# A change to a kernel

A Trainium2 kernel in raw Bass. Each change is traced through the code before it is run; then its result is given, and at the end why.

## The inputs

From the reference program:

~~~python
D_MODEL = 1024
BATCH = 1
SEQ = 256
DEPTH = 2
HEAD_DIM = 64
CHUNK = 64
FOX_HEADS = 4
FOX_BLOCK = 128
GLA_HEADS = 4
GLA_LOWRANK = 16
GLA_TAU = 16.0
RET_HEADS = 4
ROPE_THETA = 10000.0
SSD_HEADS = 8
SSD_GROUPS = 2
SSD_STATE = 64
SSD_CONV = 4
SSD_INNER = SSD_HEADS * HEAD_DIM
SSD_CONV_CH = SSD_INNER + 2 * SSD_GROUPS * SSD_STATE
FOX_W = FOX_HEADS * HEAD_DIM
GLA_W = GLA_HEADS * HEAD_DIM
RET_W = RET_HEADS * HEAD_DIM
N_BRANCH = 4
FFN_HIDDEN = ((8 * D_MODEL + 3 * 256 - 1) // (3 * 256)) * 256
NORM_EPS = 1e-6
IN_SPLITS = (FOX_W, FOX_W, FOX_W, FOX_HEADS,
             GLA_W, GLA_W, GLA_W, GLA_LOWRANK, GLA_W,
             RET_W, RET_W, RET_W, RET_W,
             SSD_INNER, SSD_CONV_CH, SSD_HEADS,
             N_BRANCH * D_MODEL)
N_IN = sum(IN_SPLITS)
N_BRANCHES = 4
BRANCH_WIDTH = D_MODEL // N_BRANCHES
MOBA_HEADS = 4
MOBA_HEAD_DIM = BRANCH_WIDTH // MOBA_HEADS
MOBA_BLOCK = 256
MOBA_TOPK = 3
Q_BLOCK = 128
CONV_WIDTH = 3
DIFF_HEADS = 4
def setup_inputs(seed=0):
    out = dict(first_inputs(seed))
    for name, value in second_inputs(seed + 1).items():
        if name != "x":
            out[name + "_2"] = value
    return out
def setup_inputs(seed=0):
    import zlib
    import numpy as np
    out = dict(_drawn_inputs(seed))
    spreads = {}
    factors = {'fox_qn': 3.825,
     'fox_kn': 5.695,
     'gla_norm': 2.858,
     'ret_norm': 2.851,
     'ssd_conv_b': 3.059,
     'diff_lambda_2': 2.89,
     'ssd_norm': 2.985,
     'diff_subln_g_2': 3.668,
     'pool_scale_2': 2.999,
     'ffn_norm_g_2': 2.861}
    for name, (base, spread) in spreads.items():
        noise = np.random.default_rng([zlib.crc32(name.encode()), seed]).standard_normal(out[name].shape)
        drawn = base * np.exp(spread * noise) if base else spread * noise
        out[name] = jnp.asarray(drawn.astype(out[name].dtype))
    for name, factor in factors.items():
        out[name] = (out[name] * factor).astype(out[name].dtype)
    return out
~~~

## The kernel

This version passes the check below. Parts that the changes do not touch are left out, as marked.

~~~python
import math
from contextlib import ExitStack
import numpy as np
import concourse.bass as bass
from concourse import mybir
F32 = mybir.dt.float32
F32R = mybir.dt.float32r
I32 = mybir.dt.int32
U32 = mybir.dt.uint32
ALU = mybir.AluOpType
ACT = mybir.ActivationFunctionType
AX = mybir.AxisListType.X
P = 128
D = 1024
S = 256
KT = D // P
NT = S // P
L1 = 2
# ... lines 19 to 22 left out
NE = 8
# ... lines 24 to 26 left out
RAW = 6
# ... lines 28 to 33 left out
W1SMALL = [(1540, 16), (768, 4), (4116, 8)]
# ... lines 35 to 37 left out
def constants():
    a = np.arange(P)
    j, t = a[:, None], a[None, :]
    parts = [
        ("triu", (j <= t) * 1.0),
        ("ones", np.ones((P, P))),
        ("after", (j > t) * 1.0),
        ("trimid", (j <= t) * 1.0 - (j <= 63) * 1.0),
        ("clamp", np.concatenate([(j <= t) * BIG, np.full((P, P), BIG), (j <= t) * BIG], 1)),
        ("negmask", (t > j) * NEG),
        ("rel", np.concatenate([np.where(t >= j, t - j, 1e30), P + t - j], 1)),
        ("flip", (j + t == P - 1) * 1.0),
        ("half", (j // 64 == np.arange(2)[None]) * 1.0),
        ("halfs", (j // 64 == np.arange(2)[None]) * 0.125),
        ("quarter", (j // 32 == np.arange(4)[None]) * 32 ** -0.5),
        ("experts", np.zeros((P, 1)) + np.arange(NE)[None]),
        ("countdown", np.zeros((P, 1)) + NE - np.arange(NE)[None]),
        ("slots", np.zeros((P, 1)) + np.arange(P)[None]),
        ("freq", np.zeros((P, 1)) + (np.float32(10000.0) ** (-np.arange(32, dtype=np.float32) / np.float32(32)))[None]),
    ]
    at = 0
    for name, m in parts:
        CST[name] = (at, m.shape[1])
        at += m.shape[1]
    return np.concatenate([m.astype(np.float32) for _, m in parts], 1)
def identity():
    return np.eye(P, dtype=np.float32)
def bias_buckets():
    d = 255 - np.arange(384)
    n = np.maximum(d, 0)
    nf = np.maximum(n, 16).astype(np.float32)
    large = 16 + (np.log(nf / np.float32(16)) / np.float32(math.log(8.0)) * np.float32(16)).astype(np.int32)
    bucket = np.where(n < 16, n, np.minimum(large, 31))
    return np.concatenate([(bucket[None] == np.arange(32)[:, None]) * 1.0, (d < 0)[None] * NEG], 0).astype(np.float32)
def pool_matrices():
    s, t = np.arange(S)[:, None], np.arange(S)[None]
    out = []
    for w in (2, 4, 8, 16):
        m = ((s <= t) & (s > t - w)) / np.minimum(t + 1, w) - (s == t)
# ... lines 77 to 82 stand in the diff
    6: [("fs0", [0]), ("fs1", [1])], 7: [("fs2", [2]), ("fs3", [3])],
    8: [("ft0", [0]), ("ft1", [1])], 9: [("ft2", [2]), ("ft3", [3])],
    10: [("fy", [0])], 11: [("gt", [1, 2, 3])],
# ... lines 86 to 97 left out
def program(nc, a, out, stop=99):
    ctx = ExitStack()
    with ctx:
        ctx.enter_context(nc.allow_non_contiguous_dma("small parameters"))
# ... lines 102 to 105 left out
        top = [base + (-base) % 64]
        def sb(name, shape, dtype=F32, at=None):
            size = int(np.prod(shape[1:])) * 4
            if at is None:
                at = top[0]
                top[0] += size + (-size) % 32
                assert top[0] <= base + room, (name, top[0] - base, room)
            return nc.alloc_sbuf_tensor_at(name, shape, dtype, offset=at)
        ring_at = top[0]
        raw = sb("raw", [P, RAW, 2048])
        lo = sb("w_lo", [P, RAW, 2048], F32R, at=ring_at)
# ... lines 117 to 120 left out
        u_at = top[0]
        u = sb("u", [P, NT, 4096])
        g_at = top[0]
# ... lines 124 to 132 left out
        hrow = sb("hrow", [P, NT, D], at=g_at)
        rope_t = sb("rope_t", [P, 3, NT, 8, 32], at=g_at + 8192)
        sq = sb("sq", [P, NT, 512], at=g_at + 16384)
        fgain = sb("fgain", [P, D], at=g_at + 16384)
        NC = max(v[0] + v[1] for v in CST.values())
        cst = sb("cst", [P, NC])
        def C(name, lo_=0, n=None):
# ... lines 140 to 156 stand in the diff
        gw2 = sb("gw2", [16, L1, 256])
        rot = sb("rot", [P, 2, NT, 32])
        narT = sb("narT", [28, S])
        z = sb("z", [P, NT, 268])
        dtv = sb("dtv", [P, NT, 8])
        E_at = top[0]
        E = sb("E", [P, 6, 256])
        zlog = sb("zlog", [P, NT, 268], at=E_at)
        tg = sb("tg", [P, NT, 256], at=g_at + 28672)
        ysq = sb("ysq", [P, NT, 256], at=g_at + 30720)
        ctanh = sb("ctanh", [P, 2, S], at=g_at + 14336)
# ... lines 168 to 172 left out
        kE_at = top[0]
# ... lines 174 to 176 left out
        type1_end = top[0]
        top[0] = type1_at
        router = sb("router", [P, KT, NE])
        router_hi = sb("router_hi", [P, KT, NE], F32R)
        router_lo = sb("router_lo", [P, KT, NE], F32R)
        wgrp = sb("wgrp", [64, L1, 4, 64])
        biasT = sb("biasT", [P, 8, S])
        poolw = sb("poolw", [P, 4, 384])
        p2_at = top[0]
# ... lines 186 to 189 left out
        type2_end = top[0]
        top[0] = max(type1_end, type2_end)
        ybT = sb("ybT", [P, 2, S], at=u_at + 4 * 2560)
        plT = sb("plT", [64, 4, S], at=u_at + 4 * 2560 + 2048)
        onehot = sb("onehot", [33, 384], at=g_at + 20480)
# ... lines 195 to 201 stand in the diff
        gate8 = sb("gate8", [P, NT, 8], at=u_at + 15360)
        m8 = sb("m8", [P, NT, 8], at=u_at + 15424)
        i8 = sb("i8", [P, NT, 8], U32, at=u_at + 15488)
# ... lines 205 to 214 left out
        moe_sq = sb("moe_sq", [P, NT, D], at=g_at + 20480)
        jobs_f = sb("jobs_f", [P, 4], at=u_at + 16384)
        jobs_i = sb("jobs_i", [P, 4], I32, at=u_at + 16448)
        if top[0] > base + room:
# ... lines 219 to 222 left out
        def sem(name):
            return ctx.enter_context(nc.semaphore(name))
        full = [sem(f"bank_full{i}") for i in range(8)]
        free = [sem(f"bank_free{i}") for i in range(8)]
        raw_full = [sem(f"raw_full{i}") for i in range(RAW)]
        hi_ready = sem("hi_ready")
        lo_ready = sem("lo_ready")
# ... lines 230 to 241 stand in the diff
        route_m, route_e = sem("route_max"), sem("route_exp")
        chosen_ready, routed = sem("chosen_ready"), sem("routed")
        router_rounded, router_split = sem("router_rounded"), sem("router_split")
        rows_gained = sem("rows_gained")
        pick_ready = sem("pick_ready")
        gather_hi = sem("gather_hi")
        moe_gain_in = sem("moe_gain_in")
        dve_link, act_link, pool_link = sem("vector_link"), sem("scalar_link"), sem("pool_link")
        STEPS = dict(z_abs=1, z_log=1, decay=1, fox_ss=1, fox_rstd=1, fox_qn=1, builds=12, fox_max=4,
# ... lines 251 to 255 left out
        T = {name: sem(name) for name in STEPS}
        def at(name, l, n=1):
# ... lines 258 to 268 left out
        for l in range(L1):
            phases += [("norm", l, "mix1"), ("mix1", l), ("norm", l, "ffn1"), ("ffn1", l)]
        for l in range(L1):
# ... lines 272 to 277 left out
        for k in phases:
            XREADY.append(last_x)
# ... lines 280 to 303 left out
            else:
                J = FFJ[k[0]]
                FFB[k] = ffb
                if k[0] == "moe":
                    claim((k, "logits"), X[0])
                    claim((k, "router"), X[0])
# ... lines 310 to 381 left out
        def _(sp):
            def slot(c, it=0, eo=0, per=0):
                if c >= RAW:
                    sp.wait_ge(w_used, c - RAW + 1 + 6 * it + per * eo)
                return c % RAW
            def columns(c, w, k0, runs):
                s = slot(c)
                dst = raw[:, s, :].rearrange("p (k n) -> p k n", k=4)
                src = w.rearrange("(k p) n -> p k n", p=P)[:, k0:k0 + 4]
                if len(runs) == 1:
                    (f, n), = runs
                    sp.dma_start(dst[:, 0:2], src[:, 0:2, f:f + n]).then_inc(raw_full[s], 16)
                    sp.dma_start(dst[:, 2:4], src[:, 2:4, f:f + n]).then_inc(raw_full[s], 16)
                else:
                    for i, (f, n) in enumerate(runs):
                        sp.dma_start(dst[:, :, 256 * i:256 * i + n], src[:, :, f:f + n]).then_inc(raw_full[s], 16)
            def rows(c, w, k0):
                s = slot(c)
                for i in range(2):
                    sp.dma_start(raw[:, s, 1024 * i:1024 * i + 1024],
                                 w[(k0 + i) * P:(k0 + i + 1) * P, :]).then_inc(raw_full[s], 16)
            def feed_forward(c0, J, wa, wb, wd, eo=0, per=0):
                va, vb = (w.rearrange("(k p) n -> p k n", p=P) for w in (wa, wb))
                def up(j, it, c, k0):
                    s = slot(c0 + c, it, eo, per)
                    dst = raw[:, s, :].rearrange("p (k n) -> p k n", k=4)
                    f = j * FB + it * (2 * FB)
                    sp.dma_start(dst[:, :, 0:FB], va[:, k0:k0 + 4, bass.ds(f, FB)]).then_inc(raw_full[s], 16)
                    sp.dma_start(dst[:, :, FB:2 * FB], vb[:, k0:k0 + 4, bass.ds(f, FB)]).then_inc(raw_full[s], 16)
                def down(j, it, c):
                    s = slot(c0 + c, it, eo, per)
                    for i in range(2):
                        f = j * FB + i * P + it * (2 * FB)
# ... lines 415 to 440 stand in the diff
                if k[0] == "norm":
                    continue
                c0, l = CH[k], k[1]
                if k[0] in ("mix1", "mix2"):
                    w, runs, ups, wo = ((a["w_in"][l], W1RUNS, [a["w_up_a"][l], a["w_up_b"][l], a["w_up_c"][l], a["w_up_d"][l]],
# ... lines 446 to 453 stand in the diff
                    for wu in ups:
                        for k0 in range(0, wu.shape[0] // P, 2):
                            rows(c0, wu, k0)
                            c0 += 1
                    for k0 in range(0, KT, 2):
# ... lines 459 to 464 left out
                else:
# ... lines 466 to 469 left out
                    with sp.Fori(0, NE) as e:
                        job(e, e)
                    sp.wait_ge(routed, 1)
                    nj = sp.value_load(jobs_i[0:1, MORE:MORE + 1], min_val=NE, max_val=NE + MORE)
                    with sp.If(nj > NE):
                        with sp.Fori(NE, nj) as e:
                            job(e, sp.value_load(jobs_i[0:1, bass.ds(e - NE, 1)], min_val=0, max_val=NE - 1))
                    for i in range(2):
                        s = slot(c0 + i, 0, nj, 3 * J)
                        for h in range(2):
                            sp.dma_start(raw[:, s, 1024 * h:1024 * h + 1024], wts[2][0, 0:P, :]).then_inc(raw_full[s], 16)
            for t in range(NT):
                sp.wait_ge(norm_h, NT * len([k for k in phases if k[0] == "moe"]) + t + 1)
                sp.dma_start(out[t * P:t * P + P, :], hrow[:, t, :]).then_inc(stored, 16)
            sp.wait_ge(stored, 16 * NT)
        @block.tensor
        def _(pe):
            mm = nc.tensor.matmul
            ident = ident_t[:, :]
            def tr(dst, src):
                return nc.tensor.transpose(dst, src, ident)
            def gemm_half(banks, c, k0, start, stop, it=0):
                s, h = c % RAW, c % HI
# ... lines 493 to 501 left out
            def gemm_rows(banks, c, lhs, first, final, it=0, by_half=False):
                s, h = c % RAW, c % HI
# ... lines 504 to 525 left out
            def transposes_to(key, b, srcs):
                pe.wait_ge(free[b], use(key, b))
                for i, src in enumerate(srcs):
                    last = tr(bank[b][:, i * P:(i + 1) * P], src)
# ... lines 530 to 552 left out
            def attend1(k, pos):
                l = k[1]
                if pos == 0:
                    b, key = X[0], (k, "narrow")
# ... lines 557 to 559 left out
                    for kt in range(KT):
                        mm(o, wsm_hi[:, kt, :], xhi[:, kt, :], start=kt == 0, stop=False)
                        mm(o, wsm_hi[:, kt, :], xlo[:, kt, :], start=False, stop=False)
                        last = mm(o, wsm_lo[:, l, kt, :], xhi[:, kt, :], start=False, stop=kt == KT - 1)
                    last.then_inc(full[b], 1)
                elif pos == 1:
                    pe.wait_ge(free[X[0]], ev((k, "narrow"), X[0]))
# ... lines 567 to 573 left out
                    for t in range(NT):
                        last = mm(bank[b][:, t * 256:t * 256 + 256], narT[0:16, t * P:t * P + P], gw2[0:16, l, :], start=True, stop=True)
                    last.then_inc(full[b], 1)
                elif pos == 4:
                    pe.wait_ge(T["fox_qn"], at("fox_qn", l))
# ... lines 579 to 588 left out
                elif pos in (6, 7):
                    for h in (0, 1) if pos == 6 else (2, 3):
# ... lines 591 to 601 left out
                        mm(o[:, P:2 * P], C("ones"), Bld[:, h, 0:P], start=False, stop=False)
# ... lines 603 to 682 left out
            def attend2(k, pos):
# ... lines 684 to 708 left out
                elif pos == 8:
                    gemm_waits(k, 3)
                    if l == 0:
                        pe.wait_ge(par2_loaded, 16 * NPAR2)
# ... lines 713 to 754 left out
            def mixer(k):
# ... lines 756 to 760 left out
                for pos in range(2 * nb):
                    n, half = divmod(pos, 2)
# ... lines 763 to 766 left out
                    gemm_half(banks, c0 + pos, 4 * half, half == 0, half == 1)
                    if pos == 0:
                        for i in (2, 3):
                            pe.wait_ge(free[X[i]], ev(("norm", l, k[0]), X[i]))
                        if k == phases[1]:
                            pe.wait_ge(cst_loaded, 16)
# ... lines 773 to 814 left out
                def merged_columns(half):
                    pe.wait_ge(T[name], at(name, l, 2 * half + 2))
                    for i in (2 * half, 2 * half + 1):
# ... lines 818 to 827 left out
            def feed_forward(k, J):
                c0 = CH[k]
                def up(j, it, c, half):
                    if j == 0:
                        for i in (2 * half, 2 * half + 1):
                            pe.wait_ge(free[X[i]], ev(("norm", k[1], k[0]), X[i]))
                    banks = [gbank(j, t) for t in range(NT)]
                    if half == 0:
                        for b in banks:
                            pe.wait_ge(free[b], use((k, "U", j), b) + 2 * it)
                    gemm_half(banks, c0 + c, 4 * half, half == 0, half == 1, it)
# ... lines 839 to 871 left out
            def expert_job(k, J, e):
                c0, per = CH[k], 3 * J
                def up(j, it, c, half):
                    b = j % 2
                    if half == 0:
                        pe.wait_ge(free[b], use((k, "U", j), b) + 2 * it + JU[b] * e)
                    if j == 0:
                        pe.wait_ge(free[2 + half], ev((k, "gather"), 2 + half) + JU[2 + half] * e)
                    s, h = (c0 + c) % RAW, (c0 + c) % HI
                    pe.wait_ge(lo_ready, c0 + c + 1 + 6 * it + per * e)
                    for m in range(4):
                        kt, w = 4 * half + m, slice(m * 512, m * 512 + 512)
                        mm(bank[b][:, :], xhi[:, kt, 0:P], hi[:, h, w], start=kt == 0, stop=False)
                        mm(bank[b][:, :], xlo[:, kt, 0:P], hi[:, h, w], start=False, stop=False)
                        last = mm(bank[b][:, :], xhi[:, kt, 0:P], lo[:, s, w], start=False, stop=kt == KT - 1)
# ... lines 887 to 899 left out
                def down(j, it, c):
# ... lines 901 to 904 left out
                    s, h = (c0 + c) % RAW, (c0 + c) % HI
# ... lines 906 to 917 left out
            for k, ready in zip(phases, XREADY):
# ... lines 919 to 924 left out
                else:
# ... lines 926 to 929 left out
                    for kt in range(KT):
# ... lines 931 to 933 left out
                        last = mm(o, router_lo[:, kt, :], xhi[:, kt, :], start=False, stop=kt == KT - 1)
                    last.then_inc(full[b], 1)
                    pe.wait_ge(free[b], use((k, "router"), b))
# ... lines 937 to 943 left out
                    for o, m in ((8, "triu"), (16, "ones")):
                        mm(bank[b][:, o:o + 8], C("ones"), chosen[:, 0, :], start=True, stop=False)
# ... lines 946 to 952 left out
        def _(act):
# ... lines 954 to 958 left out
            def go(dst, src, f, **kw):
                return nc.scalar.activation(dst, src, f, **kw)
            def conv(c, it=0, eo=0, per=0):
                if c >= END and not per:
                    return
                act.wait_ge(raw_full[c % RAW], 32 * (c // RAW + 1) + 32 * it + 32 * (per // RAW) * eo)
                if c >= HI:
                    act.wait_ge(w_used, c - HI + 1 + 6 * it + per * eo)
                go(hi[:, c % HI, :], raw[:, c % RAW, :], ACT.Copy).then_inc(hi_ready, 1)
            def rsqrt(dst, src, n, eps, done):
                link(go(dst, src, ACT.Ln, scale=1.0 / n, bias=eps))
                go(dst, dst, ACT.Exp, scale=-0.5).then_inc(done, 1)
            def norm(k, n, ready, before=lambda t: None):
# ... lines 972 to 986 left out
                    return
                if k[2] == "moe":
# ... lines 989 to 995 stand in the diff
                    for j in range(2):
# ... lines 997 to 1005 stand in the diff
                        act.wait_ge(narrow_loaded, 16 * NNARROW)
                    go(wsm_hi[:, :, :], wsm[:, k[1]], ACT.Copy).then_inc(narrow_rounded, 1)
            def gain_col(k, kt):
                l, f = k[1], k[2]
                return cols1[:, l, kt:kt + 1] if f == "mix1" else cols1[:, l, 8 + kt:9 + kt] if f == "ffn1" \
                    else cols2[:, l, kt:kt + 1] if f == "mix2" else cols2[:, l, 8 + kt:9 + kt]
            def softmax_exp(key, b, h, dst, max_sem, max_val):
                act.wait_ge(max_sem, max_val)
                go(dst[:, 0:P], bank[b][:, 0:P], ACT.Exp, bias=small[:, 16 + 2 * h:17 + 2 * h], accum_out=small[:, 32 + h:33 + h])
                go(dst[:, P:3 * P], bank[b][:, P:3 * P], ACT.Exp, bias=small[:, 17 + 2 * h:18 + 2 * h],
                   accum_out=small[:, 36 + h:37 + h]).then_inc(free[b], 1)
            def evac(key, b, dst, src, f=ACT.Copy, **kw):
                go(dst, src, f, **kw).then_inc(free[b], 1)
# ... lines 1019 to 1040 left out
            def work1(k, pos):
# ... lines 1042 to 1048 left out
                if pos == 0:
                    wait_full((k, "narrow"), X[0])
# ... lines 1051 to 1057 left out
                elif pos == 4:
                    wait_full((k, "fqk"), X[1])
                    evac(0, X[1], kT[:, :, :].rearrange("p a b -> p (a b)"), bank[X[1]][:, :], scale=cols1[:, l, 27:28])
                    wait_full((k, "fqk"), X[0])
                    for m in range(2):
                        last = go(qM[:, m].rearrange("p a b -> p (a b)"), bank[X[0]][:, :], ACT.Copy, scale=cols1[:, l, 58 + m:59 + m])
# ... lines 1064 to 1177 left out
            def mixer(k):
# ... lines 1179 to 1181 left out
                for pos in range(2 * nb):
                    conv(c0 + pos + 2)
# ... lines 1184 to 1186 left out
                yc = cols1[:, l, 16:26] if first else cols2[:, l, 17:25]
                for i in range(ny):
                    hi_tiles(k, "yT", i, "y_hi" if first else "y_hi_b", l, yc)
                for pos in range(2 * nb, 2 * nb + ny):
                    conv(c0 + pos + 2)
                for i in range(4):
                    hi_tiles(k, "mT", i, "m_hi" if first else "m_hi_b", l, None)
                for pos in range(2 * nb + ny, 2 * nb + ny + 4):
                    conv(c0 + pos + 2)
            def feed_forward(k, J):
                c0 = CH[k]
                def up_done(j, it, c):
                    conv(c0 + c + 2, it)
# ... lines 1200 to 1207 left out
                walk(act, J, lambda j, it, c: conv(c0 + c + 2, it), turn, up_done, lambda j, it, c: conv(c0 + c + 2, it))
# ... lines 1209 to 1213 left out
            def expert_job(k, J, e):
                c0, per = CH[k], 3 * J
                def up_done(j, it, c):
                    conv(c0 + c + 2, it, e, per)
# ... lines 1218 to 1223 left out
                walk(act, J, lambda j, it, c: conv(c0 + c + 2, it, e, per), turn, up_done,
                     lambda j, it, c: conv(c0 + c + 2, it, e, per), late=lambda: gathered(k, e + 1))
# ... lines 1226 to 1228 left out
            def setup():
                act.wait_ge(setup_v, 1)
                for i in range(2):
                    last = go(rot[:, i], ang[:, i], ACT.Sin)
                for l in range(L1):
# ... lines 1234 to 1257 stand in the diff
                    norm(k, n, ready)
                    n += 1
                elif k[0] in ("mix1", "mix2"):
# ... lines 1261 to 1283 left out
        def _(dve):
# ... lines 1285 to 1290 left out
            def conv(c, it=0, eo=0, per=0):
                if c >= END and not per:
                    return
                dve.wait_ge(hi_ready, c + 1 + 6 * it + per * eo)
                V.tensor_tensor(lo[:, c % RAW, :], raw[:, c % RAW, :], hi[:, c % HI, :].bitcast(F32),
                                ALU.subtract).then_inc(lo_ready, 1)
            def lo_tiles(b, hi_sem, hi_val, i, gain):
                dve.wait_ge(hi_sem, hi_val)
                for j in range(2):
                    kt = 2 * i + j
                    src = bank[b][:, j * 256:j * 256 + 256]
                    g = gain(kt)
                    last = V.scalar_tensor_tensor(out=xlo[:, kt, :], in0=src, scalar=g, in1=xhi[:, kt, :].bitcast(F32),
                                                  op0=ALU.mult, op1=ALU.subtract)
                last.then_inc(free[b], 1)
# ... lines 1306 to 1312 stand in the diff
                    for t in range(NT):
                        V.scalar_tensor_tensor(out=hrow[:, t, :], in0=x[:, t, :], scalar=nstat[:, 4 + t:5 + t], in1=fgain[:, :],
                                               op0=ALU.mult, op1=ALU.mult).then_inc(norm_h, 1)
                    return
                if f == "moe":
                    dve.wait_ge(router_rounded, 1)
                    V.tensor_tensor(router_lo[:, :, :], router[:, :, :], router_hi[:, :, :].bitcast(F32), ALU.subtract).then_inc(router_split, 1)
                col = (lambda kt: cols1[:, l, kt:kt + 1]) if f == "mix1" else (lambda kt: cols1[:, l, 8 + kt:9 + kt]) if f == "ffn1" \
# ... lines 1321 to 1329 stand in the diff
            def wait_full(key, b):
                dve.wait_ge(full[b], fl(key, b))
            def out_of(k, n):
# ... lines 1333 to 1340 left out
            def bc(ap, n):
                return ap.unsqueeze(3).to_broadcast([P, NT, ap.shape[2], n])
# ... lines 1343 to 1361 left out
            def convolve(k, i):
                l, b, key = k[1], X[2 if i < 2 else 1], (k, f"xt{i}")
                wait_full(key, b)
                cw = lambda tap, j: cols1[:, l, 28 + 6 * tap + j:29 + 6 * tap + j]
                src = [bank[b][:, j * 256:j * 256 + 256] for j in range(2)]
                for j in range(2):
                    last = V.tensor_scalar(E[:, 2 * i + j, :], src[j], cw(3, 2 * i + j), cols1[:, l, 52 + 2 * i + j:53 + 2 * i + j],
                                           ALU.mult, ALU.add)
                link(last)
                for sh in (1, 2, 3):
                    for j in range(2):
                        dst = E[:, 2 * i + j, sh:S]
                        last = V.scalar_tensor_tensor(out=dst, in0=src[j][:, 0:S - sh], scalar=cw(3 - sh, 2 * i + j), in1=dst,
# ... lines 1375 to 1380 left out
            def convolved(k, i):
# ... lines 1382 to 1385 left out
                if i == 2:
                    dve.wait_ge(T["xbc"], at("xbc", l, 3))
                    for g in range(2):
                        last = V.tensor_scalar(kT[:, g, :], E[:, 5, :], C("half", g, 1), None, ALU.mult)
                    last.then_inc(T["ssd_c"], 1)
            def clamp_to(dst, b, key, done=None):
                wait_full(key, b)
                V.tensor_tensor(dst, bank[b][:, 0:384], C("clamp"), ALU.min).then_inc(free[b], 1)
                dve.wait_ge(free[b], ev(key, b))
                r = V.scalar_tensor_tensor(out=dst, in0=C("clamp"), scalar=-1.0, in1=dst, op0=ALU.mult, op1=ALU.max)
# ... lines 1396 to 1398 left out
            def work1(k, pos):
# ... lines 1400 to 1403 left out
                elif pos == 2:
# ... lines 1405 to 1412 left out
                    for t in range(NT):
                        last = V.scalar_tensor_tensor(out=z[:, t, 256:268], in0=bank[X[1]][:, 28 * t + 16:28 * t + 28],
                                                      scalar=nstat[:, 4 + t:5 + t], in1=brow[:, l, :], op0=ALU.mult, op1=ALU.add)
# ... lines 1416 to 1419 left out
                elif pos == 3:
# ... lines 1421 to 1428 left out
                    V.scalar_tensor_tensor(out=z[:, :, 260:268], in0=dtv[:, :, :], scalar=-1.0,
                                           in1=heads8[:, l, 0:8].unsqueeze(1).to_broadcast([P, NT, 8]), op0=ALU.mult,
# ... lines 1431 to 1433 left out
                    V.tensor_tensor(q, q, bc(small[:, 0:16].rearrange("p (t h) -> p t h", t=2), HD), ALU.mult).then_inc(T["fox_qn"], 1)
# ... lines 1435 to 1514 left out
            def work2(k, pos):
# ... lines 1516 to 1527 left out
                elif pos == 6:
                    cw = lambda tap, j: conv2[:, l, 2 * tap + j:2 * tap + j + 1]
# ... lines 1530 to 1534 left out
                    for sh in (1, 2):
                        for j in range(2):
                            dst = ybT[:, j, sh:S]
                            last = V.scalar_tensor_tensor(out=dst, in0=bank[b][:, j * 256:j * 256 + S - sh], scalar=cw(2 - sh, j), in1=dst,
# ... lines 1539 to 1556 left out
                elif pos in (12, 17):
# ... lines 1558 to 1563 left out
                    for t in range(NT):
                        for i in (1, 3):
                            cc = 40 + 4 * t + i
                            last = V.tensor_scalar(small[:, cc:cc + 1], small[:, cc:cc + 1], lam[:, l, 2:3], None, ALU.mult)
                    link(last)
                    for i in range(2):
                        for t, s in ((0, slice(0, P)), (1, slice(P, 3 * P))):
                            cc = 40 + 4 * t + 2 * i + 1
                            last = V.tensor_scalar(P2m[:, 2 * i + 1, s], P2m[:, 2 * i + 1, s], small[:, cc:cc + 1], None, ALU.mult)
                        link(last)
                        for t, s in ((0, slice(0, P)), (1, slice(P, 3 * P))):
                            cc = 40 + 4 * t + 2 * i
                            last = V.scalar_tensor_tensor(out=P2m[:, 2 * i, s], in0=P2m[:, 2 * i, s], scalar=small[:, cc:cc + 1],
# ... lines 1577 to 1595 left out
            def mixer(k):
# ... lines 1597 to 1599 left out
                for pos in range(2 * nb):
                    conv(c0 + pos + 2)
# ... lines 1602 to 1608 left out
                yc = cols1[:, l, 16:26] if first else cols2[:, l, 17:25]
# ... lines 1610 to 1614 left out
                def share(br, banks, t, n):
                    b = banks[2 * t + n]
                    gg = gates[:, t, br * 1024 + n * 512:br * 1024 + n * 512 + 512]
                    dst = u[:, t, n * 512:n * 512 + 512] if br == 0 else gg
                    V.scalar_tensor_tensor(out=dst, in0=gg, scalar=1.0, in1=bank[b][:, :], op0=ALU.add, op1=ALU.mult).then_inc(free[b], 1)
                for br in range(4):
                    banks = (0, 1, 2, 3) if br % 2 == 0 else X
                    for j in range(2 if first and br == 3 else 1):
                        conv(c0 + pos + 2)
# ... lines 1624 to 1644 left out
                def split(half):
                    for i in (2 * half, 2 * half + 1):
# ... lines 1647 to 1655 left out
                for j in range(4):
                    conv(c0 + pos + 2)
# ... lines 1658 to 1667 left out
            def feed_forward(k, J):
                c0, f0 = CH[k], FFB[k]
                def up_done(j, it, c):
                    conv(c0 + c + 2, it)
# ... lines 1672 to 1682 left out
                walk(dve, J, lambda j, it, c: conv(c0 + c + 2, it), turn, up_done, lambda j, it, c: conv(c0 + c + 2, it))
# ... lines 1684 to 1709 left out
            def expert_job(k, J, e):
                c0, per, f0 = CH[k], 3 * J, FFB[k]
                def up_done(j, it, c):
                    conv(c0 + c + 2, it, e, per)
# ... lines 1714 to 1725 left out
                walk(dve, J, lambda j, it, c: conv(c0 + c + 2, it, e, per), turn, up_done,
                     lambda j, it, c: conv(c0 + c + 2, it, e, per), middle, lambda: gathered(k, e + 1))
            def route(k):
                b, key = X[0], (k, "router")
# ... lines 1730 to 1783 left out
                link(V.tensor_scalar(jobs_f[:, 0:MORE], jobs_f[:, 0:MORE], float(NE - 1), None, ALU.min))
                link(V.tensor_scalar_add(jobs_f[:, MORE:MORE + 1], jobs_f[:, MORE:MORE + 1], float(NE)))
                V.tensor_copy(jobs_i[:, :], jobs_f[:, :]).then_inc(routed, 1)
# ... lines 1787 to 1794 stand in the diff
                link(last)
                A, Kt_, R = ang[:, 0], ang[:, 2], ang[:, 3]
                link(V.tensor_scalar(Kt_, A, 1.0 / (2 * math.pi), 12582912.0, ALU.mult, ALU.add))
# ... lines 1798 to 1806 left out
                for l in range(L1):
                    for m in range(2):
                        V.tensor_scalar(cols1[:, l, 58 + m:59 + m], cols1[:, l, 26:27], C("halfs", m, 1), None, ALU.mult)
                    V.tensor_scalar(cols1[:, l, 22:26], cols1[:, l, 22:26], 0.5, None, ALU.mult)
                    V.tensor_scalar(cols1[:, l, 28:58], cols1[:, l, 28:58], 0.5, None, ALU.mult)
                    link(V.tensor_scalar(cols1[:, l, 18:21:2], cols1[:, l, 18:21:2], 0.5, None, ALU.mult))
                    last = V.tensor_copy(cols1[:, l, 19:22:2], cols1[:, l, 18:21:2])
                for i in range(2):
                    last = V.tensor_tensor(lam_in[:, :, 2 * i], lam_in[:, :, 2 * i], lam_in[:, :, 2 * i + 1], ALU.mult)
                for l in range(L1):
                    V.tensor_scalar(cols2[:, l, 23:24], cols2[:, l, 23:24], 1.0 - LAM_INIT[l], None, ALU.mult)
                    last = V.tensor_scalar(lam[:, l, 3:4], C("ones", 0, 1), LAM_INIT[l], None, ALU.mult)
                link(last)
                for l in range(L1):
                    V.tensor_copy(cols2[:, l, 24:25], cols2[:, l, 23:24])
                for i in range(2):
                    last = V.tensor_reduce(lam[:, :, i:i + 1], lam_in[:, :, 2 * i], AX, ALU.add)
                last.then_inc(setup_v, 1)
            def negative_lambda():
                link(V.tensor_tensor(lam[:, :, 2:3], lam[:, :, 1:2], lam[:, :, 0:1], ALU.subtract))
                link(V.tensor_tensor(lam[:, :, 2:3], lam[:, :, 2:3], lam[:, :, 3:4], ALU.subtract))
# ... lines 1828 to 1836 stand in the diff
                if k[0] == "norm":
                    norm(k, n)
                    n += 1
# ... lines 1840 to 1847 left out
                    scattered(k, nj)
            norm(("norm", 0, None), n)
        @block.gpsimd
# ... lines 1851 to 1875 stand in the diff
                last.then_inc(T["builds"], 1)
            def mix1(k):
                l, c0 = k[1], CH[k]
# ... lines 1879 to 1908 left out
                for r in range(2):
                    for t in range(NT):
                        xs = u[:, t, U1["xbc"] + 256 * r:U1["xbc"] + 256 * r + 256].rearrange("p (h d) -> p h d", d=HD)
                        last = G.tensor_tensor(qM[:, r, t, :].rearrange("p (h d) -> p h d", d=HD), xs,
                                               heads8[:, l, 8 + 4 * r:12 + 4 * r].unsqueeze(2).to_broadcast([P, 4, HD]), ALU.mult)
# ... lines 1914 to 1931 left out
            for k, ready in zip(phases, XREADY):
                if k[0] == "norm" and k[2] == "mix2" and k[1] == 0:
                    for b, v in ready:
# ... lines 1935 to 1944 stand in the diff
                    pool.wait_ge(moe_gain_in, 16)
                    for t in range(NT):
                        G.tensor_tensor(hrow[:, t, :], x[:, t, :], mgain[:, :], ALU.mult).then_inc(rows_gained, 1)
                elif k[0] == "norm" and k[2] == "mix1" and k[1] > 0:
                    for b, v in ready:
                        pool.wait_ge(free[b], v)
                    pool.dma_start(glab[:, :], a["gla_b"][k[1]].partition_broadcast(P)).then_inc(glab_loaded, 16)
# ... lines 1952 to 1954 left out
                elif k[0] == "mix2":
                    merge(k)
                    if k[1] == L1 - 1 and ("moe", k[1]) in phases:
                        pool.wait_ge(full[X[2]], fl((k, "dy1"), X[2]))
                        pool.dma_start(mgain[:, :], a["ffn_norm_g_2"][k[1]].partition_broadcast(P)).then_inc(moe_gain_in, 16)
            for b, v in last_x:
                pool.wait_ge(free[b], v)
            pool.dma_start(fgain[:, :], a["final_norm_g_2"].partition_broadcast(P)).then_inc(fgain_in, 16)
FFJ = {"ffn1": FH1 // FB, "ffn2": FH1 // FB, "moe": FH2 // FB}
LAM_INIT = [0.8 - 0.6 * math.exp(-0.3 * i) for i in range(L1)]
# ... lines 1965 to 1985 stand in the diff
    program(nc, a, out)
    r = run(nc, [{f"in_{name}": v for name, v in arrays.items()}], core_ids=[0])
    return r.results[0]["out"].reshape(1, S, D)
~~~

## The check

Each version is built for the chip and then run in the instruction-level simulator with its race detector on. The run must end, and the outputs must be finite and agree with the reference within bounds. A version can fail by a data race, a semaphore race, a deadlock, NaN or inf, wrong values, a read of memory that it has not written, or a refusal by the build. The simulator fills memory that was never written with NaN and refuses most reads of bytes that still belong to an earlier tile. The race detector takes semaphore waits and drains, with what follows from them, as order. Queue order serves between TensorE's matmuls and transposes, except in the row-tile case below; on another engine it does not order a compute instruction's write after an earlier compute instruction's read, whatever the distance. It also counts as data races, when nothing orders them, two engines on one PSUM bank and 32-partition quadrant, reads included; two matmuls from different row tiles of one tiling mode into one bank and quadrant; and two Pool instructions in which different Q7 cores both read or both write the same 16 partitions, the cores being counted from each operand's start partition. A wait on an engine's compute instruction covers its earlier compute instructions. Most reads of SBUF or PSUM bytes last written under another tensor's name are refused, padding included.

## Change 1, to the kernel above

~~~diff
--- before.py
+++ after.py
@@ -77,6 +77,40 @@
         out.append(np.concatenate([m[:P, :], m[P:, P:]], 1))
     return np.stack(out, 1).astype(np.float32)
 constants()
+PAR = {}
+def parameter_block(v):
+    def cols(m):
+        return m.reshape(L1, -1, P).transpose(2, 0, 1)
+    def twice(m):
+        return np.concatenate([m, m], 1).T[:, :, None]
+    def same(m):
+        return np.broadcast_to(m[None], (P,) + m.shape)
+    one = lambda n: np.ones((P, L1, n), np.float32)
+    none = lambda n: np.zeros((P, L1, n), np.float32)
+    taps = lambda m: np.concatenate([cols(m[:, w]) for w in range(m.shape[1])], 2)
+    half = lambda m: np.concatenate([twice(m), none(1)], 2)
+    parts = [
+        ("cols1", [cols(v["ln1"]), cols(v["ln2"]), one(2), half(v["gla_norm"]), half(v["ret_norm"]), cols(v["ssd_norm"]),
+                   twice(v["fox_qn"]), twice(v["fox_kn"]), taps(v["ssd_conv_w"]), cols(v["ssd_conv_b"]), none(2)]),
+        ("cols2", [cols(v["mix_norm_g_2"]), cols(v["ffn_norm_g_2"]), none(1), one(4), cols(v["pool_scale_2"]), half(v["diff_subln_g_2"])]),
+        ("heads8", [same(v["ssd_a_log"]), same(v["ssd_d"])]),
+        ("conv2", [taps(v["conv_w_2"])]),
+        ("brow", [same(v["fox_bf"]), same(v["ssd_dt_bias"])]),
+        ("lam_in", [same(v["diff_lambda_2"].reshape(L1, P))]),
+        ("posi", [v["positions"][0].reshape(NT, P).T.copy().view(np.float32)]),
+    ]
+    at, out = 0, []
+    for name, ms in parts:
+        m = np.concatenate(ms, ms[0].ndim - 1).reshape(P, -1)
+        m = np.concatenate([m, np.zeros((P, -m.shape[1] % 8), m.dtype)], 1)
+        PAR[name] = (at, m.shape[1])
+        at += m.shape[1]
+        out.append(m)
+    return np.ascontiguousarray(np.concatenate(out, 1).astype(np.float32))
+def narrow_block(v):
+    w = np.concatenate([v["w_in"][:, :, f:f + n] for f, n in W1SMALL], 2)
+    return np.ascontiguousarray(w.reshape(L1, KT, P, 28).transpose(2, 0, 1, 3).reshape(P, L1 * KT * 28))
+NPARF = sum(n + -n % 8 for n in (L1 * 60, L1 * 25, L1 * 16, L1 * 6, L1 * 12, L1 * 128, NT))
 G1 = {
     0: [("narrow", [0])], 1: [("nt", [1]), ("zg", [2])],
     4: [("fqk", [0, 1])], 5: [("cum", [2, 3])],
@@ -140,17 +174,18 @@
             at, w = CST[name]
             return cst[:, at + lo_:at + (w if n is None else lo_ + n)]
         ident_t = sb("ident_t", [P, P])
-        cols1 = sb("cols1", [P, L1, 60])
-        cols2 = sb("cols2", [P, L1, 25])
-        heads8 = sb("heads8", [P, L1, 16])
-        lam_in = sb("lam_in", [P, L1, 4, 32])
+        par = sb("par", [P, NPARF])
+        def group(name, n):
+            return par[:, PAR[name][0]:PAR[name][0] + n]
+        cols1, cols2, heads8, conv2, brow = (group(name, L1 * n).rearrange("p (l n) -> p l n", l=L1) for name, n in (
+            ("cols1", 60), ("cols2", 25), ("heads8", 16), ("conv2", 6), ("brow", 12)))
+        lam_in = group("lam_in", L1 * P).rearrange("p (l i n) -> p l i n", l=L1, i=4)
+        posi = group("posi", NT).bitcast(I32)
         lam = sb("lam", [P, L1, 6])
         small = sb("small", [P, 64])
         epst = sb("epst", [P, 2])
-        conv2 = sb("conv2", [P, L1, 6])
         nstat = sb("nstat", [P, 8])
         type1_at = top[0]
-        brow = sb("brow", [P, L1, 12])
         nar_at = top[0]
         wsm = sb("wsm", [P, L1, KT, 28])
         wsm_lo = sb("wsm_lo", [P, L1, KT, 28], F32R, at=nar_at)
@@ -195,7 +230,6 @@
         tabT = sb("tabT", [8, 384], at=g_at + 22016)
         tab = sb("tab", [33, 8], at=g_at + 23552)
         ang = sb("ang", [P, 4, NT, 32], at=g_at + 24576)
-        posi = sb("posi", [P, NT], I32, at=g_at + 25600)
         posf = sb("posf", [P, NT], at=g_at + 25600 + 64)
         wsm_hi = sb("wsm_hi", [P, KT, 28], F32R, at=g_at + 26624)
         glab = sb("glab", [P, 256], at=g_at + 27648)
@@ -230,12 +264,11 @@
         w_used = sem("w_used")
         half_done = sem("half_done")
         x_loaded, cst_loaded, par_loaded = sem("x_loaded"), sem("cst_loaded"), sem("par_loaded")
-        par_sp_loaded = sem("par_sp_loaded")
         narrow_rounded, narrow_split, glab_loaded = sem("narrow_rounded"), sem("narrow_split"), sem("glab_loaded")
         ident_loaded, bias_loaded = sem("ident_loaded"), sem("bias_loaded")
         par2_loaded, rows_out, bias_in, fgain_in, stored = (sem(n) for n in
             ("par2_loaded", "bias_rows_out", "bias_in", "final_gain_in", "stored"))
-        gain1_loaded, narrow_loaded, tiles_set = sem("gain1_loaded"), sem("narrow_loaded"), sem("constant_tiles_set")
+        narrow_loaded, tiles_set = sem("narrow_loaded"), sem("constant_tiles_set")
         setup_v, setup_s = sem("setup_vector"), sem("setup_scalar")
         norm_rstd, norm_h, norm_hi = sem("norm_rstd"), sem("norm_rows"), sem("norm_hi")
         silu_done, ghi_done = sem("silu_done"), sem("gated_hi")
@@ -415,26 +448,6 @@
                         sp.dma_start(raw[:, s, 1024 * i:1024 * i + 1024], wd[bass.ds(f, P), :]).then_inc(raw_full[s], 16)
                 walk(sp, J, lambda j, it, c: up(j, it, c, 0), lambda j, it: None,
                      lambda j, it, c: up(j, it, c, 4), down)
-            def load(dst, src):
-                sp.dma_start(dst, src).then_inc(par_sp_loaded, 16)
-            def by_tile(name, dst, taps=False):
-                for l in range(L1):
-                    load(dst[:, l], a[name][l].rearrange("w (k p) -> p (w k)" if taps else "(k p) -> p k", p=P))
-            def parameters():
-                for name, cc in (("gla_norm", 18), ("ret_norm", 20)):
-                    for h in range(2):
-                        load(cols1[64 * h:64 * h + 64, :, cc], a[name].rearrange("l p -> p l"))
-                by_tile("ln2", cols1[:, :, 8:16])
-                by_tile("ssd_norm", cols1[:, :, 22:26])
-                by_tile("ssd_conv_w", cols1[:, :, 28:52], True)
-                by_tile("ssd_conv_b", cols1[:, :, 52:58])
-                by_tile("mix_norm_g_2", cols2[:, :, 0:8])
-                by_tile("ffn_norm_g_2", cols2[:, :, 8:16])
-                by_tile("conv_w_2", conv2[:, :, :], True)
-                by_tile("pool_scale_2", cols2[:, :, 21:23])
-                for h in range(2):
-                    load(cols2[64 * h:64 * h + 64, :, 23], a["diff_subln_g_2"].rearrange("l p -> p l"))
-                load(lam_in[:, :, :, :], a["diff_lambda_2"].partition_broadcast(P))
             for t in range(NT):
                 sp.dma_start(x[:, t, :], a["x"][0, t * P:t * P + P, :]).then_inc(x_loaded, 16)
             for k in phases:
@@ -446,8 +459,8 @@
                                          a["w_out"][l]) if k[0] == "mix1" else
                                         (a["w_in_2"][l], W2RUNS, [a["branch_proj_2"][l, i] for i in range(4)], a["w_out_2"][l]))
                     for n, run in enumerate(runs):
-                        if c0 == RAW:
-                            parameters()
+                        if c0 == 2:
+                            sp.dma_start(cst[:, :], a["cst"]).then_inc(cst_loaded, 16)
                         columns(c0, w, 0, run)
                         columns(c0 + 1, w, 4, run)
                         c0 += 2
@@ -989,7 +1002,7 @@
                     act.wait_ge(par2_loaded, 16 * NPAR2)
                     go(router_hi[:, :, :], router[:, :, :], ACT.Copy).then_inc(router_rounded, 1)
                 if n == 0:
-                    act.wait_ge(gain1_loaded, 16 * L1)
+                    act.wait_ge(par_loaded, 16)
                 for i in range(4):
                     b = X[i]
                     act.wait_ge(full[b], fl(k, b))
@@ -997,9 +1010,8 @@
                         kt = 2 * i + j
                         last = go(xhi[:, kt, :], bank[b][:, j * 256:j * 256 + 256], ACT.Copy, scale=gain_col(k, kt))
                     last.then_inc(norm_hi, 1)
-                if n == 0:
-                    conv(0)
-                    conv(1)
+                    if n == 0 and i % 2 == 1:
+                        conv(i // 2)
                 statistics()
                 if k[2] == "mix1":
                     if k[1] == 0:
@@ -1234,24 +1246,12 @@
                     go(heads8[:, l, 0:8], heads8[:, l, 0:8], ACT.Exp)
                 go(lam[:, :, 0:2], lam[:, :, 0:2], ACT.Exp).then_inc(setup_s, 1)
             eps1, eps2 = epst[:, 0:1], epst[:, 1:2]
-            def gain(dst, src):
-                act.dma_start(dst, src).then_inc(gain1_loaded, 16)
-            def narrow(dst, src):
-                act.dma_start(dst, src).then_inc(narrow_loaded, 16)
             act.dma_start(ident_t[:, :], a["ident"]).then_inc(ident_loaded, 16)
-            for l in range(L1):
-                gain(cols1[:, l, 0:8], a["ln1"][l].rearrange("(k p) -> p k", p=P))
+            act.dma_start(par[:, :], a["par"]).then_inc(par_loaded, 16)
+            act.dma_start(wsm[:, :, :, :].rearrange("p l k n -> p (l k n)"), a["narrow"]).then_inc(narrow_loaded, 16)
+            act.dma_start(gw2[0:16, :, :], a["gla_w2"].rearrange("l r n -> r l n")).then_inc(narrow_loaded, 16)
             act.wait_ge(tiles_set, 1)
             link(go(nstat[:, 0:1], epst[:, 0:1], ACT.Exp))
-            o = 0
-            for f, w in W1SMALL:
-                narrow(wsm[:, :, :, o:o + w].rearrange("p l k n -> p (l k) n"),
-                       a["w_in"].rearrange("l (k p) n -> p (l k) n", p=P)[:, :, f:f + w])
-                o += w
-            narrow(brow[:, :, 0:4], a["fox_bf"].partition_broadcast(P))
-            narrow(brow[:, :, 4:12], a["ssd_dt_bias"].partition_broadcast(P))
-            narrow(gw2[0:16, :, :], a["gla_w2"].rearrange("l r n -> r l n"))
-            act.dma_start(cst[:, :], a["cst"]).then_inc(cst_loaded, 16)
             n = 0
             for k, ready in zip(phases, XREADY):
                 if k[0] == "norm":
@@ -1306,7 +1306,7 @@
             def norm(k, n):
                 l, f = k[1], k[2]
                 if n == 0:
-                    dve.wait_ge(gain1_loaded, 16 * L1)
+                    dve.wait_ge(par_loaded, 16)
                 if f is None:
                     dve.wait_ge(norm_rstd, n + 1)
                     dve.wait_ge(fgain_in, 16)
@@ -1321,9 +1321,8 @@
                     else (lambda kt: cols2[:, l, kt:kt + 1]) if f == "mix2" else (lambda kt: cols2[:, l, 8 + kt:9 + kt])
                 for i in range(4):
                     lo_tiles(X[i], norm_hi, 4 * n + i + 1, i, col)
-                if n == 0:
-                    conv(0)
-                    conv(1)
+                    if n == 0 and i % 2 == 1:
+                        conv(i // 2)
                 if f == "mix1":
                     dve.wait_ge(narrow_rounded, l + 1)
                     V.tensor_tensor(wsm_lo[:, l], wsm[:, l], wsm_hi[:, :, :].bitcast(F32), ALU.subtract).then_inc(narrow_split, 1)
@@ -1787,8 +1786,6 @@
                 dve.wait_ge(routed, 1)
             def setup():
                 dve.wait_ge(cst_loaded, 16)
-                dve.wait_ge(par_loaded, 16 * NPAR_POOL)
-                dve.wait_ge(par_sp_loaded, 16 * NPAR_SP)
                 link(V.tensor_copy(posf[:, :], posi[:, :]))
                 for t in range(NT):
                     last = V.tensor_scalar(ang[:, 0, t, :], C("freq"), posf[:, t:t + 1], None, ALU.mult)
@@ -1828,9 +1825,7 @@
             for b in range(8):
                 V.memset(small[:, 56 + b:57 + b], 0.0).then_inc(free[b], 1)
             V.memset(epst[:, 0:1], 1e-6)
-            V.memset(epst[:, 1:2], 1e-5)
-            V.memset(cols1[:, :, 16:18], 1.0)
-            V.memset(cols2[:, :, 17:21], 1.0).then_inc(tiles_set, 1)
+            V.memset(epst[:, 1:2], 1e-5).then_inc(tiles_set, 1)
             dve.wait_ge(tiles_set, 1)
             n = 0
             for k in phases:
@@ -1851,25 +1846,16 @@
         def _(pool):
             G = nc.gpsimd
             links = [0]
-            loads = [0, 0]
             def link(ins):
                 links[0] += 1
                 ins.then_inc(pool_link, 1)
                 pool.wait_ge(pool_link, links[0])
-            def load(dst, src, second=False):
-                loads[second] += 1
-                pool.dma_start(dst, src).then_inc(par2_loaded if second else par_loaded, 16)
+            def load(dst, src):
+                pool.dma_start(dst, src).then_inc(par2_loaded, 16)
             pool.dma_start(onehot[:, :], a["onehot"]).then_inc(bias_loaded, 16)
             pool.dma_start(tab[0:32, :], a["bias_table_2"]).then_inc(bias_loaded, 16)
             pool.dma_start(tab[32:33, :], a["ones8"]).then_inc(bias_loaded, 16)
             pool.dma_start(glab[:, :], a["gla_b"][0].partition_broadcast(P)).then_inc(glab_loaded, 16)
-            load(posi[:, :], a["positions"][0].rearrange("(t p) -> p t", p=P))
-            load(heads8[:, :, 0:8], a["ssd_a_log"].partition_broadcast(P))
-            load(heads8[:, :, 8:16], a["ssd_d"].partition_broadcast(P))
-            for name, cc in (("fox_qn", 26), ("fox_kn", 27)):
-                for h in range(2):
-                    load(cols1[64 * h:64 * h + 64, :, cc], a[name].rearrange("l p -> p l"))
-            assert loads[0] == NPAR_POOL, loads
             def build(k, h, col, slot):
                 for j, (m, t) in enumerate((("after", 0), ("ones", 1), ("after", 1))):
                     last = G.tensor_scalar(Bld[:, slot, j * P:j * P + P], C(m), z[:, t, col:col + 1], None, ALU.mult)
@@ -1935,10 +1921,9 @@
                         pool.wait_ge(free[b], v)
                     pool.dma_start(biasT[:, :, :], bass.AP(scratch.tensor, 0, [[1, P], [384, 8], [1, S]])).then_inc(bias_in, 16)
                     for l in range(L1):
-                        load(wgrp[:, l], a["pool_w_2"][l].rearrange("g c d -> c g d"), True)
-                    load(router[:, :, :], a["moe_router_2"][0].rearrange("(k p) n -> p k n", p=P), True)
-                    load(poolw[:, :, :], a["poolw"], True)
-                    assert loads[1] == NPAR2, loads
+                        load(wgrp[:, l], a["pool_w_2"][l].rearrange("g c d -> c g d"))
+                    load(router[:, :, :], a["moe_router_2"][0].rearrange("(k p) n -> p k n", p=P))
+                    load(poolw[:, :, :], a["poolw"])
                 elif k[0] == "norm" and k[2] == "moe":
                     for b, v in ready:
                         pool.wait_ge(free[b], v)
@@ -1965,21 +1950,24 @@
 LOG_GAMMA = [float(np.log(np.float32(1.0) - np.float32(2.0) ** np.float32(-5.0 - h))) for h in range(RH)]
 TWO_PI_2 = float(np.float32(2 * math.pi - 6.28125))
 TWO_PI_3 = 2 * math.pi - 6.28125 - TWO_PI_2
-NPAR_POOL = 3 + 4
-NPAR_SP = 4 + 8 * L1 + 2 + 1
-NNARROW = 6
+NNARROW = 2
 NPAR2 = L1 + 2
 _INS = ["x", "positions", "ln1", "ln2", "w_in", "fox_bf", "fox_qn", "fox_kn", "gla_w2", "gla_b", "gla_norm", "ret_norm",
         "ssd_conv_w", "ssd_conv_b", "ssd_dt_bias", "ssd_a_log", "ssd_d", "ssd_norm", "w_up_a", "w_up_b", "w_up_c", "w_up_d",
         "w_out", "w_ffn_in", "w_ffn_out", "bias_table_2", "mix_norm_g_2", "w_in_2", "conv_w_2", "pool_w_2", "pool_scale_2",
         "diff_lambda_2", "diff_subln_g_2", "branch_proj_2", "w_out_2", "ffn_norm_g_2", "dense_w1_2", "dense_w3_2",
         "dense_w2_2", "moe_router_2", "moe_w1_2", "moe_w3_2", "moe_w2_2", "final_norm_g_2"]
+_PACKED = ["positions", "ln1", "ln2", "fox_bf", "fox_qn", "fox_kn", "gla_norm", "ret_norm", "ssd_conv_w", "ssd_conv_b", "ssd_dt_bias",
+           "ssd_a_log", "ssd_d", "ssd_norm", "mix_norm_g_2", "conv_w_2", "pool_scale_2", "diff_lambda_2", "diff_subln_g_2"]
 def kernel(**inputs):
     import concourse.bacc as bacc
     from concourse.bass_utils import run_bass_kernel_spmd as run
     nc = bacc.Bacc("TRN2", target_bir_lowering=False, num_devices=1)
     arrays = {name: np.ascontiguousarray(inputs[name]) for name in _INS}
     arrays.update(cst=constants(), ident=identity(), onehot=bias_buckets(), poolw=pool_matrices(), ones8=np.ones((1, 8), np.float32))
+    arrays.update(par=parameter_block(inputs), narrow=narrow_block(inputs))
+    for name in _PACKED:
+        del arrays[name]
     a = {name: nc.dram_tensor(f"in_{name}", v.shape, mybir.dt.from_np(v.dtype), kind="ExternalInput").ap()
          for name, v in arrays.items()}
     out = nc.dram_tensor("out", (S, D), F32, kind="ExternalOutput").ap()
~~~

### Trace

Step 1, the hunks in order.
- Host: `parameter_block`, `narrow_block`, `PAR`, `NPARF` are added.
- SBUF: `par` replaces `cols1`, `cols2`, `heads8`, `lam_in`, `conv2`, `brow` as tensors; `posi` becomes a bitcast view of `par` and its slot at g_at+25600 goes.
- Semaphores: `par_sp_loaded` and `gain1_loaded` go.
- SP: `parameters()` goes; the `cst` load moves here under `if c0 == 2`.
- ACT: norm 0 waits `par_loaded` 16; conv(0) and conv(1) move inside the tile loop; many small loads become `par`, `narrow`, `gw2`.
- DVE: the same wait and interleaving; setup loses two waits; the memsets of ones go, and `tiles_set` moves to the second `epst` memset.
- Pool: `load` serves `par2_loaded` only.
- Tail: `NNARROW = 2`; `_PACKED` names leave the DRAM inputs.

Step 2. Does the packed layout match the old columns?
- `cols1`: ln1 0:8, ln2 8:16, ones 16:18, gla 18 and zero 19, ret 20 and zero 21, ssd_norm 22:26 (512/128 = 4), fox_qn 26, fox_kn 27, taps 4×6 at 28:52, bias 52:58, zeros 58:60. That is 60, and each index equals the one in the removed loads (18, 20, 8:16, 22:26, 28:52, 52:58, 26, 27).
- `cols` gives [p, l, k] from element k·128+p, which is "(k p) -> p k". Tap w is followed by k, as "p (w k)" was.
- `cols2`: 8+8+1+4+2+2 = 25, with ones at 17:21, pool_scale at 21:23, subln at 23. It matches.
- `heads8` is a_log 0:8 then d 8:16; `conv2` is 3×2 = 6; `brow` is 4+8 = 12; `lam_in` is 4·32 = 128 per layer.

`twice` stacks 64 values twice, as the h loop over partitions 0 and 64 did.

Step 3. Are widths and offsets consistent? Per group: 120, 50→56, 32, 12→16, 24, 256, 2→8. The sum is 512. `NPARF` pads the same seven numbers, also 512. The DMA moves [128, 512] to [128, 512]. `PAR` is filled by `arrays.update(par=parameter_block(inputs)...)`, which stands before `program(nc, a, out)`, so `group` finds its offsets.

Step 4. Do the positions survive as float bits? `.T.copy().view(np.float32)` reinterprets same-width integers; `concatenate` and `astype(np.float32)` on float32 only copy. The DMA has equal dtypes, so no cast. The read is `V.tensor_copy(posf[:, :], posi[:, :])` with `posi` an I32 view, so the integer is converted. Element [p, t] is position 128t+p, as "(t p) -> p t" gave. The start is column 504, byte 2016, four-byte aligned. The tensor name is `par` for both write and read.

Step 5. Space. Gone outside the overlay: 480+224+128+1024+64 = 1920 bytes; inside type 1, `brow` 96. Added: 2048. The type 1 end moves by +32 and the type 2 end by +128. The total cannot be formed, since allocation lines are left out; growth is small. All offsets stay multiples of 32.

Step 6. Who orders the first reads of `par`? The writer is `act.dma_start(par[:, :], a["par"]).then_inc(par_loaded, 16)`, one DMA, so 16 is its full count and all the data has landed. No memset now writes those bytes beside it.
- ACT: `act.wait_ge(par_loaded, 16)` precedes `scale=gain_col(k, kt)` in norm 0.
- DVE: `dve.wait_ge(par_loaded, 16)` stands at the top of `norm` when n is 0.

Step 7. DVE setup lost its parameter waits. Can it run before norm 0? Lines 1828 to 1836 stand whole in the diff: memsets, `dve.wait_ge(tiles_set, 1)`, `n = 0`, `for k in phases:`. Next comes `if k[0] == "norm": norm(k, n)`, and phases[0] is the layer 0 norm. No setup call stands between, and the wait is the first statement of `norm`. Wherever the call is among the left-out lines, it follows that wait. The other operand, `C("freq")`, is closed by `dve.wait_ge(cst_loaded, 16)`, which stays.

Step 8. Other readers. ACT setup begins with `act.wait_ge(setup_v, 1)`. ACT's Exp on `heads8[:, l, 0:8]` and Pool's read of columns 8:16 touch disjoint bytes. Pool has no printed wait on `par_loaded`; its `xs` comes from `u`, which is produced after engines that waited for `par`, though Pool's exact waits are in left-out lines. The old loads also put no printed wait before it, so the link does not rest on the removed `load` calls: issuing a DMA from Pool orders nothing about its landing, as the Trainium skill's "DMA: Bandwidth & Descriptors" says. `brow` and `conv2` are read by DVE, after its own wait.

Step 9. Narrow loads. `NNARROW` is 2 and two DMAs increment `narrow_loaded`: `narrow` and `gw2`, 32 in all; `act.wait_ge(narrow_loaded, 16 * NNARROW)` asks for 32, the full sum, so a partial count cannot satisfy it. `narrow_block` concatenates in `W1SMALL` order 16, 4, 8 = 28, then lays out [p, l, k, n]; 2·8·28 = 448 columns match the flattened `wsm`. `brow` no longer belongs to this count and is covered by step 6.

Step 10. Is the `cst` load issued exactly once, and early enough? `conv(0)` in norm 0 fixes the first mixer's chunks at 0. The run loop has c0 = 0, 2, 4, 6; at 2 the load is issued. Later phases start higher. Chunks 0 and 1 have c < RAW, so `slot` does not wait, and SP reaches the load without any other engine. The PE wait at `k == phases[1]` and the DVE wait in setup are therefore always met.

Step 11. The conv interleaving: can ACT and DVE block each other? ACT: tiles 0, 1 (norm_hi 1, 2), conv(0), tiles 2, 3 (norm_hi 3, 4), conv(1). conv(0) waits `raw_full[0]` ≥ 32, from two unconditional SP DMAs. DVE: lo tiles 0, 1, then `hi_ready` ≥ 1, then lo tiles 2, 3, then `hi_ready` ≥ 2. Each wait looks only at an ACT instruction earlier in the same pattern, and ACT waits for nothing from DVE's conv. `hi_ready` and `lo_ready` still count 1, 2 in order. The layer 1 norms have n > 0 and skip it.

Step 12. `tiles_set`. Its increment is now on `V.memset(epst[:, 1:2], 1e-5)`, the last of the memsets; ACT's wait at 1 covers the earlier ones, both `epst` columns included. The ones formerly set by memset come from `one(2)` and `one(4)`.

Step 13. View legality. `cols1[:, l, 18:21:2]` and `lam_in[:, :, 2 * i]` now index rearranged views of `par`; the partition stays dim 0 with one row per step, and later dims stay inside the 512-column row. Starts are all partition 0, so the two-input quadrant rule of VectorE is untouched.

Step 14. Removed DRAM names. Every printed use of a `_PACKED` name is deleted in the diff; `ffn_norm_g_2` is still read by the `mgain` load and is not in `_PACKED`. Pool's `par2_loaded` gets 2+1+1 = 4 loads, equal to `NPAR2`.

Step 15. Weighing. No fault was found. The riskiest new access is DVE setup's read of `posi` and the columns without its old waits; `dve.wait_ge(par_loaded, 16)` at the head of norm 0 closes it. What remains is the unseen space total and Pool's left-out waits. The forecast is that the version passes.

Verdict before the run: it passes the check (chance of passing: 89 in 100).

### Result

The version passed the check. It also gave the right result on a Trainium2 chip.

## Why change 1 passed

A near version read memory that it had not written, or went out of bounds:

~~~text
RuntimeError: Attempt to read data for sbuf tensor cols1_72 (id: 30) accessed memory that's potentially conflicting with
  - par_71 (line 147, 
~~~

From that version to this one:

~~~diff
--- before.py
+++ after.py
@@ -175,13 +175,11 @@
             return cst[:, at + lo_:at + (w if n is None else lo_ + n)]
         ident_t = sb("ident_t", [P, P])
-        par_at = top[0]
         par = sb("par", [P, NPARF])
-        cols1 = sb("cols1", [P, L1, 60], at=par_at + 4 * PAR["cols1"][0])
-        cols2 = sb("cols2", [P, L1, 25], at=par_at + 4 * PAR["cols2"][0])
-        heads8 = sb("heads8", [P, L1, 16], at=par_at + 4 * PAR["heads8"][0])
-        conv2 = sb("conv2", [P, L1, 6], at=par_at + 4 * PAR["conv2"][0])
-        brow = sb("brow", [P, L1, 12], at=par_at + 4 * PAR["brow"][0])
-        lam_in = sb("lam_in", [P, L1, 4, 32], at=par_at + 4 * PAR["lam_in"][0])
-        posi = sb("posi", [P, NT], I32, at=par_at + 4 * PAR["posi"][0])
+        def group(name, n):
+            return par[:, PAR[name][0]:PAR[name][0] + n]
+        cols1, cols2, heads8, conv2, brow = (group(name, L1 * n).rearrange("p (l n) -> p l n", l=L1) for name, n in (
+            ("cols1", 60), ("cols2", 25), ("heads8", 16), ("conv2", 6), ("brow", 12)))
+        lam_in = group("lam_in", L1 * P).rearrange("p (l i n) -> p l i n", l=L1, i=4)
+        posi = group("posi", NT).bitcast(I32)
         lam = sb("lam", [P, L1, 6])
         small = sb("small", [P, 64])
~~~

The easiest place to break was the change from seven separately allocated, separately loaded tensors to one block filled by a single DMA. `act.dma_start(par[:, :], a["par"]).then_inc(par_loaded, 16)` writes the bytes under the name `par`, so every reader must reach them as `par` too.

The passing version ensures this. `group` returns `par[:, PAR[name][0]:PAR[name][0] + n]`, and `cols1`, `cols2`, `heads8`, `conv2`, `brow`, `lam_in` and `posi` are slices, rearrangements or a bitcast of that tensor.

The near version allocated each as its own tensor over the same bytes, as in `cols1 = sb("cols1", [P, L1, 60], at=par_at + 4 * PAR["cols1"][0])`. Its message names a read of `cols1_72` conflicting with `par_71`, which is that aliasing. The check states the rule: most reads of bytes last written under another tensor's name are refused. The addresses in that version were the same, so on a chip it would likely have read the intended values; not run.

Order holds separately. ACT's norm 0 waits `act.wait_ge(par_loaded, 16)` before its gain columns, and DVE's `norm`, when `n` is 0, first waits with `dve.wait_ge(par_loaded, 16)`. The DMA page of the Trainium skill says the full 16 means the data has landed.

The trace in hindsight. No conclusion is found false. One detail is: step 10 lists the run loop's `c0` as 0, 2, 4, 6, but `G1` has groups at positions up to 29 and the loop over `pos` takes two chunks a run, so `c0` goes on past 6; it still equals 2 exactly once. Step 4 touched the deciding point, "The tensor name is `par` for both write and read", but tested it only for `posi`; step 13 calls `cols1` and `lam_in` views of `par` without drawing the naming rule from that. The last step ranks setup's removed waits as riskiest, a real ordering question but not the one where the near version broke. Steps 5 and 8 rested on left-out lines, the space total and Pool's waits before reading `heads8`; the pass settles both for this check. The recounts hold: 512 columns, `posi` at column 504, 2048 bytes against 1920 outside the overlay.

To carry over. When several small tensors are packed into one block loaded by one DMA, check that every reader is a view of the tensor the DMA writes, not a new tensor allocated over its bytes, and that each reading engine follows a wait for the full count.
